# A change to a kernel

A Trainium2 kernel in raw Bass. Each change is traced through the code before it is run; then its result is given, and at the end why.

## The inputs

From the reference program:

~~~python
D_MODEL = 1024
BATCH = 1
SEQ = 1024
DEPTH = 1
HEAD_DIM = 64
D_ATTN = D_MODEL // 2
N_HEADS = D_ATTN // HEAD_DIM
DILATED_GROUPS = ((128, 1), (512, 4), (2048, 16))
N_GROUPS = len(DILATED_GROUPS)
N_QKV = 3 * N_GROUPS * N_HEADS * HEAD_DIM
D_HYENA = D_MODEL // 2
HYENA_ORDER = 2
FILTER_EMB = 33
FILTER_WIDTH = 64
DECAY_TARGET = 1e-2
FAST_DECAY_PCT = 0.3
SLOW_DECAY_PCT = 1.5
N_IN = N_QKV + D_ATTN + 3 * D_HYENA + D_HYENA + 2 * D_MODEL
DEEPNORM_ALPHA = (2 * DEPTH) ** 0.25
DEEPNORM_BETA = (8 * DEPTH) ** -0.25
LN_EPS = 1e-5
D_MIX = D_MODEL
SSM_WIDTH = D_MIX // 2
SSM_GROUP = 16
SSM_GROUPS = SSM_WIDTH // SSM_GROUP
SSM_STATE = 64
MLA_HEADS = 4
QK_NOPE = 128
QK_ROPE = 64
QK_DIM = QK_NOPE + QK_ROPE
V_HEAD = 128
MLA_WIDTH = MLA_HEADS * V_HEAD
Q_LORA = 256
KV_LORA = 128
PLE_DIM = 256
ROPE_THETA = 10000.0
Q_BLOCK = 128
RMS_EPS = 1e-6
DT_MIN = 1e-3
DT_MAX = 1e-1
MAX_POS_OFFSET = 4096
DEEPNORM_ALPHA_2 = (2 * DEPTH) ** 0.25
D_IN = sum(IN_SPLITS)
def setup_inputs(seed=0):
    out = dict(first_inputs(seed))
    for name, value in second_inputs(seed + 1).items():
        if name != "x":
            out[name + "_2"] = value
    return out
def setup_inputs(seed=0):
    import zlib
    import numpy as np
    out = dict(_drawn_inputs(seed))
    spreads = {}
    factors = {'b_ada': 4.304,
     'b_in': 5.459,
     'conv_b': 4.704,
     'filt_bias': 3.695,
     'b_out': 8.0,
     'ln_b': 5.656,
     'ln_emb_b_2': 2.901,
     'a_re_2': 64.0,
     'a_im_2': 64.0,
     'log_dt_2': 64.0,
     'b_re_2': 64.0,
     'b_im_2': 64.0,
     'c_re_2': 64.0,
     'c_im_2': 64.0,
     'w_glu_2': 7.655,
     'b_glu_2': 64.0,
     'q_norm_g_2': 8.0,
     'kv_norm_g_2': 8.0,
     'ln_b_2': 2.841}
    for name, (base, spread) in spreads.items():
        noise = np.random.default_rng([zlib.crc32(name.encode()), seed]).standard_normal(out[name].shape)
        drawn = base * np.exp(spread * noise) if base else spread * noise
        out[name] = __import__('jax').numpy.asarray(drawn.astype(out[name].dtype))
    for name, factor in factors.items():
        out[name] = (out[name] * factor).astype(out[name].dtype)
    return out
~~~

## The kernel

This version passes the check below. Parts that the changes do not touch are left out, as marked.

~~~python
import math
from contextlib import ExitStack
import numpy as np
import concourse.bass as bass
from concourse import mybir
fp32 = mybir.dt.float32
fp32r = mybir.dt.float32r
i32 = mybir.dt.int32
ALU = mybir.AluOpType
ACT = mybir.ActivationFunctionType
AX = mybir.AxisListType
P = 128
ARENA = 53200
S = 1024
D = 1024
KT = D // P
NT = S // P
HD = 64
CH = 512
# ... lines 20 to 50 left out
def shape_constants():
# ... lines 52 to 62 left out
    times = np.stack([-t[:, 0], -t[back, 0]])
    times[1, 0] = -1e4
# ... lines 65 to 73 left out
        same = np.abs(key[:, :P] - q)
# ... lines 75 to 80 left out
class Count:
    def __init__(self, sem):
        self.sem, self.n = sem, 0
    def by(self, ins):
        self.n += 1
        return ins.then_inc(self.sem, 1)
class Kernel:
    def __init__(self, nc, io):
        self.nc, self.io = nc, io
# ... lines 90 to 92 left out
        self.PS = self.ctx.enter_context(nc.psum_tensor("banks", [P, 8, 512], fp32))
# ... lines 94 to 99 left out
    def at(self, off, *dims):
        assert off + int(np.prod(dims)) <= ARENA, (off, dims)
        return self.shaped(self.A[:, off:off + int(np.prod(dims))], dims)
    def part(self, name, off, *dims):
# ... lines 104 to 128 left out
def bcast_rows(ap1d, n=P):
    return ap1d.partition_broadcast(n)
TILES = 10
IDENT = 0
# ... lines 133 to 135 left out
GATE = MODT + 16
# ... lines 137 to 140 left out
HT = 1408
# ... lines 142 to 145 left out
HT_HI = 42368
SLOT = [HT + 8192 + 4096 * i for i in range(8)]
assert SLOT[7] + 4096 == HT_HI
UB = HT_HI + 8192
MERGED, WRING = SLOT[5], SLOT[7]
# ... lines 151 to 155 left out
def reduced_sine_argument(nc, link, out, x, k, quarter=0.0, signal=None):
# ... lines 157 to 168 left out
def front(K):
    nc, io, PS = K.nc, K.io, K.PS
    flat = lambda banks: banks.rearrange("p a b -> p (a b)")
    tile = lambda slot, i, n=1: K.at(SLOT[slot] + CH * i, n * CH)
    def two(a, b):
        (sa, i), (sb, j) = a, b
        first, step = SLOT[sa] + CH * i, SLOT[sb] + CH * j - SLOT[sa] - CH * i
        assert step >= CH and first + 2 * step <= ARENA
        return K.A[:, first:first + 2 * step].rearrange("p (t c) -> p t c", t=2)[:, :, 0:CH]
    both = lambda slot, i: K.at(SLOT[slot] + CH * i, 2, CH)
# ... lines 179 to 194 stand in the diff
    assert o <= UB
    o = UB
    ub = K.at(o, S); o += S
    w4_late, delta, bias_late, tcol = K.at(o, CH), K.at(o + CH, CH), K.at(o + 2 * CH, CH), K.at(o + 3 * CH, 16)
# ... lines 199 to 205 stand in the diff
    pair_dest = [K.at(MERGED + S * t, S) for t in range(8)] + [K.at(V2, S), K.at(GAT, S)]
    w = io["w_in"][0].rearrange("(k p) n -> p k n", p=P)
    gate_rows = nc.dram_tensor("gate_rows", (1, D), fp32, kind="Internal").ap()
    spilled = nc.dram_tensor("filter_spectra", (2, P, 8 * CH), fp32, kind="Internal").ap()
    T_ALL = 16 + TILES
    X1, X2, GHY = 4, 8, 12
# ... lines 212 to 227 left out
    with ExitStack() as ctx:
        s = lambda n: K.sem("fr_" + n)
        zero_ready, row0_in, row1_in, small_in, gate_in, bias_in, filt_in, decay_in = (
            s(n) for n in ("zero", "row0_in", "row1_in", "small_in", "gate_in", "bias_in", "filt_in", "decay_in"))
        x_in, wada_in, mat_in, w_in = [s(f"x_in{i}") for i in range(4)], [s(f"wada_in{i}") for i in range(6)], [s(f"mat_in{n}") for n in range(8)], [s(f"w_in{b}") for b in range(2)]
# ... lines 233 to 241 stand in the diff
        y_ready = s("y")
        block = ctx.enter_context(nc.Block())
# ... lines 244 to 252 stand in the diff
            def load_matrix(name, l):
                sp.dma_start(mats[:, l, :], io[name][l]).then_inc(mat_in[l], 16)
            sp.dma_start(ident, io["ident"]).then_inc(row1_in, 16)
            sp.dma_start(posT[0:66, :], io["posT"]).then_inc(small_in, 16)
# ... lines 257 to 293 stand in the diff
            for l in range(8):
# ... lines 295 to 309 stand in the diff
            sp.dma_start(K.branches[1], K.at(SLOT[1], 4 * S)).then_inc(K.yhy_out, 16)
        @block.gpsimd
        def _(pool):
# ... lines 313 to 332 stand in the diff
            groups = ((f_ready, 0), (hs_ready, 0), (f_ready, 8), (hs_ready, 8), (z_taken, 0), (iv_ready, 0), (z_taken, 8), (iv_ready, 8))
# ... lines 334 to 338 left out
            def network(layer):
                if layer:
                    pe.wait_ge(fn_sin, layer)
                else:
                    pe.wait_ge(small_in, 16 * 7)
                n = 66 if layer == 0 else P
                src = posT if layer == 0 else hA
                for h in range(2):
                    last = nc.tensor.matmul(PS[:, h, :], wf[0:n, layer, :], src[0:n, h * 512:(h + 1) * 512], start=True, stop=True)
                last.then_inc(fn_mm, 1)
            def filter_rows(stage, t):
# ... lines 350 to 355 stand in the diff
                    last = nc.tensor.matmul(PS[:, 4 + 2 * (t % 2) + d, :], h3[HD * d:HD * d + HD, t * P:(t + 1) * P], w4[a][HD * d:HD * d + HD, :],
                                            start=True, stop=(d == 1 or t > 0))
# ... lines 358 to 373 stand in the diff
                pe.wait_ge(ready, done // 8 * 3 + LEAF_STEP[l])
                bank_free(g, l)
                ins = leaf_inputs(l, base, first)
# ... lines 377 to 381 left out
            def inverse(a, l):
# ... lines 383 to 385 left out
                H = spectrum(a, l)
# ... lines 387 to 397 left out
            def to_rows(T):
                pe.wait_ge(conv_done, T + 1)
# ... lines 400 to 407 stand in the diff
                    if T - 2 < X2:
                        pe.wait_ge(row_ready, T - 1)
                    elif T - 2 < GHY:
# ... lines 411 to 413 left out
                for h in range(2):
                    for k in range(KT):
                        if T == 0 and k % 2 == 0:
                            pe.wait_ge(h_rest, 4 * h + k // 2 + 1)
                        if h == 1 and k == 4 and 1 <= T <= X2:
# ... lines 419 to 507 stand in the diff
                    act.wait_ge(mod_done, 6)
                if stage == 1 and l == 0:
                    act.wait_ge(spill_out, 32)
                nc.scalar.copy(K.at(SLOT[1] + 2 * CH * l, 2 * CH), flat(PS[:, 4 + 2 * (l % 2):6 + 2 * (l % 2), :])).then_inc(hs_ready, 1)
            def round_weights(T):
                act.wait_ge(w_in[T % 2], 16 * (T // 2 + 1))
                nc.scalar.copy(w_parts[T % 2][0], w_slots[:, T % 2, :]).then_inc(w_hi, 1)
            def take_rows(T):
                act.wait_ge(t_done, T + 1)
                dst, c = (z_rows if T < X1 else x1_rows), T % 4
                if T == X1:
                    act.wait_ge(hs_mm, 16)
                for h in range(2):
                    last = nc.scalar.copy(dst[:, 4 * h:4 * h + 4, c * P:(c + 1) * P], PS[:, 2 * (T % 2) + h, :].rearrange("p (i c) -> p i c", c=P))
                last.then_inc(row_ready, 1)
# ... lines 523 to 529 stand in the diff
                bias = cols1[:, c:c + 1]
# ... lines 531 to 536 left out
                for h in range(2):
                    act.wait_ge(proj_mm, 2 * T + h + 1)
                    half = slice(h * 512, (h + 1) * 512)
                    src = PS[:, 2 * (T % 2) + h, :]
                    if T < GHY:
                        dst = ub if T < X2 else x2[:, T - X2, :]
# ... lines 543 to 545 left out
                    else:
                        t, dst = T - 16, pair_dest[T - 16][:, half]
                        if t in (1, 2, 4, 5, 7, 8):
                            src, dst = src.rearrange("p (n r) -> p r n", r=8), pair_dest[t].rearrange("p (r n) -> p r n", r=8)[:, :, 64 * h:64 * h + 64]
# ... lines 550 to 553 left out
            def take_inverse(a, l):
# ... lines 555 to 557 left out
                src, dst = PS[:, 4 + 2 * (l % 2):6 + 2 * (l % 2), :], inverse_tiles(l)
                if a == 0:
                    nc.scalar.copy(dst, src).then_inc(iv_ready, 1)
# ... lines 561 to 565 left out
            def network(layer):
                act.wait_ge(fn_arg, layer + 1)
                nc.scalar.activation(h3 if layer == 2 else hA, hA, ACT.Sin).then_inc(fn_sin, 1)
# ... lines 569 to 575 left out
            act.dma_start(rows[32:36, 1, :], io["b_glu_2"].rearrange("o (n p) -> (o n) p", p=P)).then_inc(row1_in, 16)
# ... lines 577 to 639 stand in the diff
            chain = Count(order)
            def link(ins, signal=None):
                signal = signal or chain
                signal.by(ins)
                dve.wait_ge(signal.sem, signal.n)
            arguments, rows_done, taken, products, convolved = Count(fn_arg), Count(f_ready), Count(z_taken), Count(prod), Count(conv_done)
            h_leaves, z_leaves = Count(hl_ready), Count(zl_ready)
            def axpy(out, a, scalar, b, op=ALU.add, signal=None):
                link(nc.vector.scalar_tensor_tensor(out, a, scalar, b, ALU.mult, op), signal)
# ... lines 649 to 651 left out
            def network(layer):
                dve.wait_ge(fn_mm, layer + 1)
                link(nc.vector.tensor_scalar(kk, flat(PS[:, 0:2, :]), mlpc[:, layer:layer + 1], mlpc[:, 3:4], ALU.add, ALU.mult))
# ... lines 655 to 668 stand in the diff
# ... lines 669 to 692 left out
            def convolve(T):
                dve.wait_ge(p_ready, T + 1)
                u = ub if T < X2 else x2[:, T - X2, :]
                src = flat(PS[:, 2 * (T % 2):2 * (T % 2) + 2, :])
                tap = lambda j: cols1[:, 72 + 12 * j + T:73 + 12 * j + T]
                link(nc.vector.tensor_tensor(u[:, 0:S:S - 1], u[:, 0:S:S - 1], edge[:, T, :], ALU.add))
                axpy(u[:, 1:S], src[:, 0:S - 1], tap(0), u[:, 1:S])
                axpy(u[:, 0:S - 1], src[:, 1:S], tap(2), u[:, 0:S - 1], ALU.add, convolved)
            def multiply(a, l):
                H = spectrum(a, l)
                hr, hi = H[:, 0, :], H[:, 1, :]
# ... lines 704 to 706 left out
                if a == 0 and l == 0:
                    dve.wait_ge(hs_ready, 16)
# ... lines 709 to 720 left out
            def recombine_cyclic(a):
# ... lines 722 to 727 left out
                even, odd, twist = two((4, 4), (4, 6)), two((4, 5), (4, 7)), two((4, 0), (6, 2))
                link(nc.vector.tensor_tensor(two((6, 4), (6, 6)), even, both(4, 2), ALU.subtract))
# ... lines 730 to 742 stand in the diff
                                      (tile(3, 4), tile(6, 0), tile(3, 1), ALU.add), (tile(6, 0), tile(3, 1), tile(6, 0), ALU.subtract)):
                    link(nc.vector.tensor_tensor(out, a, b, op))
                axpy(two((6, 3), (6, 7)), two((3, 4), (6, 0)), R2 * C8, two((4, 7), (6, 7)))
# ... lines 746 to 790 stand in the diff
            link(nc.vector.tensor_tensor(hyc, taps[1], b_hy, ALU.mult))
            link(nc.vector.tensor_tensor(hyc, hyc, cols1[:, 108:120], ALU.add))
# ... lines 793 to 832 stand in the diff
            split_rows()
            cyclic(z_leaves)
            convolve(9)
# ... lines 836 to 845 left out
            for c in range(4):
                blocks = lambda v: v.rearrange("p (a b) -> p a b", b=P)
                yc = K.at(SLOT[6], 8, CH)[:, :, c * P:(c + 1) * P]
                dve.wait_ge(p_ready, GHY + c + 1)
# ... lines 850 to 867 left out
def dilated_attention(K):
    nc, io, PS = K.nc, K.io, K.PS
# ... lines 870 to 882 left out
    BIAS = V2 + S
    bias = K.at(BIAS, 2, 1536)
# ... lines 885 to 898 left out
    hT, cols1, ident = K.at(HT, KT, S), K.at(COLS1, N_COLS1), K.at(IDENT, P)
# ... lines 900 to 937 left out
    with ExitStack() as ctx:
# ... lines 939 to 950 left out
        def _(sp):
            def load(kind, T):
                if kind == "w":
                    if T >= TILES + 2:
                        sp.wait_ge(proj_mm, projected(T - 2))
                    c0 = tile_column(T) * P
                    sp.dma_start(w_slots[:, T % 2, :].rearrange("p (k n) -> p k n", n=P), w[:, :, c0:c0 + P]).then_inc(w_in[T % 2], 16)
# ... lines 958 to 962 left out
            for h in range(2):
                sp.dma_start(bias[:, h, :], io["dist"]).then_inc(dist_in, 16)
# ... lines 965 to 975 left out
            for k in range(KT):
                sp.dma_start(K.at(WOUT + k * D, D), wout[:, k, :]).then_inc(K.wout_in[k], 16)
            for n, v in enumerate((io["b_out"][0], io["ln_g"][0], io["ln_b"][0], io["ln_emb_g_2"], io["ln_emb_b_2"])):
                sp.dma_start(K.at(VECS + n * D, D), bcast_rows(v)).then_inc(K.vec_in, 16)
        @block.gpsimd
        def _(pool):
            def rest(kind, T):
                pool.wait_ge(w_hi, turn(kind, T))
                hi, lo = (w_parts if kind == "w" else wy_parts)[T % 2]
                raw = (w_slots if kind == "w" else wy_slots)[:, T % 2, :]
                nc.gpsimd.tensor_tensor(lo, raw, hi.bitcast(fp32), ALU.subtract).then_inc(w_rest, 1)
# ... lines 987 to 1008 left out
        def _(pe):
# ... lines 1010 to 1028 left out
            def scores(j, u):
                U = UNITS * j + u
# ... lines 1031 to 1055 left out
            def values(j, u):
                U = UNITS * j + u
# ... lines 1058 to 1128 left out
        def _(act):
            def round_weights(T):
                act.wait_ge(w_in[T % 2], 16 * ((T - TILES - 1) // 2 + 1))
                nc.scalar.copy(w_parts[T % 2][0], w_slots[:, T % 2, :]).then_inc(w_hi, 1)
# ... lines 1133 to 1153 left out
            def exponentials(j, u):
                U = UNITS * j + u
# ... lines 1156 to 1240 left out
        def _(dve):
            chain = Count(order)
            diff, weighed, outputs = Count(comb_d), Count(wts_ready), Count(y_ready)
            def link(ins, signal=chain):
                signal.by(ins)
                dve.wait_ge(signal.sem, signal.n)
            def take_scores(j, u):
                U = UNITS * j + u
# ... lines 1249 to 1264 left out
            def take_probabilities(j, u):
                U = UNITS * j + u
# ... lines 1267 to 1344 left out
        self.nc, self.dve, self.link, self.stat, self.var, self.std = nc, dve, link, stat, var_signal, std_sem
    def __call__(self, row, gamma, beta, final=None):
# ... lines 1347 to 1357 left out
    nc, io, PS = K.nc, K.io, K.PS
# ... lines 1359 to 1362 left out
    gate, merged, ident = K.at(GATE, D), K.at(MERGED, KT, S), K.at(IDENT, P)
# ... lines 1364 to 1368 left out
        x_in, mm, t_read, x_used, order = [s("x_in0"), s("x_in1")], s("mm"), s("t_read"), s("x_used"), s("order")
        var, std, row_ready, tr, tr_taken, gated = s("var"), s("std"), s("row"), s("tr"), s("tr_taken"), s("gated")
# ... lines 1371 to 1411 left out
            def take_columns(r):
                for g in range(2):
                    n = 2 * r + g
                    act.wait_ge(tr, n + 1)
                    nc.scalar.copy(x2T[:, 4 * g:4 * g + 4, r:S:8], PS[:, 4 + n % 4, :].rearrange("p (a b) -> p a b", b=P)).then_inc(tr_taken, 1)
# ... lines 1417 to 1426 left out
            def link(ins, signal=chain):
                signal.by(ins)
                dve.wait_ge(signal.sem, signal.n)
# ... lines 1430 to 1448 left out
TC = 8
NCH = S // TC
def s5_states(K):
    nc, io, PS = K.nc, K.io, K.PS
    ident, cols2, x2T = K.at(IDENT, P), K.at(COLS2, 64), K.at(X2T, KT, S)
# ... lines 1454 to 1458 left out
    M, U = K.at(S5M, 2, 16, P), K.at(S5U, 2, 16, P)
# ... lines 1460 to 1479 left out
    K.x2_rows = nc.dram_tensor("x2_rows", (P, NT * D), fp32, kind="Internal").ap()
# ... lines 1481 to 1619 left out
            def link(ins, signal=chain):
                signal.by(ins)
                dve.wait_ge(signal.sem, signal.n)
# ... lines 1623 to 1753 left out
    nc, io, PS = K.nc, K.io, K.PS
    ident, cols2, x2T = K.at(IDENT, P), K.at(COLS2, 64), K.at(X2T, KT, S)
# ... lines 1756 to 1782 left out
        rows_ready, l_tr, l_taken, sig_used = s("rows"), s("l_tr"), s("l_taken"), s("sig_used")
# ... lines 1784 to 1850 left out
            def round_weights(T):
                act.wait_ge(w_in[T % 2], 16 * (T // 2 + 1))
                nc.scalar.copy(w_parts[T % 2][0], w_slots[:, T % 2, :]).then_inc(w_hi, 1)
# ... lines 1854 to 1857 left out
            def take_projection(n):
                T, h = n // 2, n % 2
                if h == 0 and 1 <= T < 7:
                    round_weights(T + 1)
                act.wait_ge(proj_mm, n + 1)
                dst = (ysT if T < 4 else gmT)[:, T % 4, h * 512:(h + 1) * 512]
                nc.scalar.activation(dst, PS[:, 4 + h, :], ACT.Silu).then_inc(proj_ready, 1)
# ... lines 1865 to 1888 left out
            def link(ins, signal=chain):
                signal.by(ins)
                dve.wait_ge(signal.sem, signal.n)
# ... lines 1892 to 1933 left out
    nc, io, PS = K.nc, K.io, K.PS
    ident = K.at(IDENT, P)
# ... lines 1936 to 2071 left out
            def link(ins, signal=chain):
                signal.by(ins)
                dve.wait_ge(signal.sem, signal.n)
# ... lines 2075 to 2124 left out
    nc, io, PS = K.nc, K.io, K.PS
    ident = K.at(IDENT, P)
# ... lines 2127 to 2145 left out
        p_tr, p_taken, mix, u_ready, ut, u_hi, u_rest, pg, pp, sig, pp_used, var, std, row_ready = (s(n) for n in (
            "p_tr", "p_taken", "mix", "u", "ut", "u_hi", "u_rest", "pg", "pp", "sig", "pp_used", "var", "std", "row"))
# ... lines 2148 to 2254 left out
            def link(ins, signal=chain):
                signal.by(ins)
                dve.wait_ge(signal.sem, signal.n)
# ... lines 2258 to 2288 left out
    K = Kernel(nc, io)
# ... lines 2290 to 2309 left out
    arrays, io = {}, {}
# ... lines 2311 to 2313 left out
        io[name] = nc.dram_tensor(f"in_{name}", a.shape, mybir.dt.from_np(a.dtype), kind="ExternalInput").ap()
# ... lines 2315 to 2318 left out
~~~

## The check

Each version is built for the chip and then run in the instruction-level simulator with its race detector on. The run must end, and the outputs must be finite and agree with the reference within bounds. A version can fail by a data race, a semaphore race, a deadlock, NaN or inf, wrong values, a read of memory that it has not written, or a refusal by the build. The simulator fills memory that was never written with NaN and refuses most reads of bytes that still belong to an earlier tile.

## Change 1, to the kernel above

~~~diff
--- before.py
+++ after.py
@@ -179,16 +179,15 @@
     ident, cols1, cols2, modT, gate = K.at(IDENT, P), K.at(COLS1, N_COLS1), K.at(COLS2, 64), K.at(MODT, 16), K.at(GATE, D)
     mlpc, hyc, edge, mcol, one = K.at(MLPC, 4), K.at(HYC, 12), K.at(HYC + 12, 12, 2), K.at(MCOL, 1), K.at(ONE, 1)
     hT = K.at(HT, KT, S)
-    wada = [K.at(place, KT, 512) for place in (SLOT[3], SLOT[4], HT, HT + 4096, SLOT[1], SLOT[2])]
+    wada = [K.at(place, KT, 512) for place in (SLOT[3], SLOT[4], SLOT[1], SLOT[2], SLOT[1], SLOT[2])]
     mats = K.at(SLOT[0], 8, 512)
     posT, hA, kk = (K.at(SLOT[5] + S * n, S) for n in range(3))
-    xr = K.at(SLOT[6], NT, D)
+    xr = [K.at(SLOT[6], 4, D), K.at(SLOT[0], 4, D)]
     late = K.at(SLOT[5] + 4 * CH, 2, 2, CH)
-    gate_row, gate_bias = K.at(SLOT[5] + 4 * CH, D), K.at(SLOT[5] + 6 * CH, D)
+    gate_row, gate_bias = K.at(SLOT[5] + 4 * CH, CH), K.at(SLOT[5] + 6 * CH, D)
     o = HT_HI
-    mod = K.at(o, 2 * D); o += 2 * D
-    early = K.at(o, 4, 2, CH); o += 8 * CH
-    w4_first, bias_first = K.at(o, CH), K.at(o + CH, CH); o += 2 * CH
+    mod = K.at(o, D); o += D
+    w4_first, bias_first = K.at(SLOT[5], CH), K.at(SLOT[5] + CH, CH)
     wf = K.at(o, 3, P); o += 3 * P
     rows = K.at(o, 2, P); o += 2 * P
     stats, mv, rstd, nmr = K.at(o, NT, 12), K.at(o + 96, NT, 2), K.at(o + 112, NT), K.at(o + 120, NT); o += 128
@@ -199,7 +198,7 @@
     w4, bias_rows, h3 = [w4_late, w4_first], [bias_late, bias_first], gate
     z_rows, x1_rows = K.at(SLOT[6], NT, CH), K.at(SLOT[5], NT, CH)
     x2 = K.at(SLOT[1], 4, S)
-    ghy = [K.at(UB, S)] + [K.at(SLOT[0] + S * n, S) for n in range(3)]
+    ghy = [K.at(UB, S), K.at(UB + S, S), K.at(SLOT[0], S), K.at(SLOT[0] + S, S)]
     w_slots = K.at(WRING, 2, KT * P)
     w_parts = K.w_parts = [(K.part(f"fr_w{j}_hi", WRING + (2 + j) * KT * P, KT * P), K.part(f"fr_w{j}_rest", WRING + j * KT * P, KT * P)) for j in range(2)]
     K.h_parts = [(K.part(f"h{c}_hi", HT_HI + 2 * S * c, 2, S), K.part(f"h{c}_rest", HT + 2 * S * c, 2, S)) for c in range(KT // 2)]
@@ -233,9 +232,9 @@
         spill_out, h1_in = s("spill_out"), s("h1_in")
         order, rows_tr, rows_ready = s("order"), s("rows_tr"), s("rows_ready")
         fn_mm, fn_arg, fn_sin = s("fn_mm"), s("fn_arg"), s("fn_sin")
-        var, std, nmr_ready, norm_d, norm_a = s("var"), s("std"), s("nmr"), s("norm_d"), s("norm_a")
+        var, std, nmr_ready, norm_a = s("var"), s("std"), s("nmr"), s("norm_a")
         mod_done, mod_taken, col_done, modT_ready, gate_out, hyc_ready = s("mod_done"), s("mod_taken"), s("col"), s("modT"), s("gate_out"), s("hyc")
-        tr_done, hT_ready, h_hi, h_rest = s("tr"), s("hT"), s("h_hi"), s("h_rest")
+        tr_done, xt_taken, hT_ready, h_hi, h_rest = s("tr"), s("xt"), s("hT"), s("h_hi"), s("h_rest")
         f_mm, dec_ready, f_ready, hl_ready, hs_mm, hs_ready = s("f_mm"), s("dec"), s("f_ready"), s("hl"), s("hs_mm"), s("hs")
         zl_ready, zs_mm, z_taken, prod, iv_mm, iv_ready, z1_ready = s("zl"), s("zs_mm"), s("z_taken"), s("prod"), s("iv_mm"), s("iv"), s("z1")
         w_hi, w_rest, proj_mm, p_ready, conv_done, t_done, row_ready = s("w_hi"), s("w_rest"), s("proj"), s("p"), s("conv"), s("t"), s("row")
@@ -244,9 +243,7 @@
         @block.sync
         def _(sp):
             def load_w(T):
-                if T < 2:
-                    sp.wait_ge(tr_done, 16)
-                else:
+                if T >= 2:
                     sp.wait_ge(proj_mm, 2 * (T - 1))
                 c0 = tile_column(T) * P
                 sp.dma_start(w_slots[:, T % 2, :].rearrange("p (k n) -> p k n", n=P), w[:, :, c0:c0 + P]).then_inc(w_in[T % 2], 16)
@@ -257,37 +254,40 @@
             sp.wait_ge(zero_ready, 1)
             sp.dma_start(wf[0:33, 0, 0:HD], io["filt_w1"][0]).then_inc(small_in, 16)
             sp.dma_start(wf[33:66, 0, HD:P], io["filt_w1"][0]).then_inc(small_in, 16)
-            sp.dma_start(delta, bcast_rows(io["deltas"])).then_inc(decay_in, 16)
-            sp.dma_start(tcol, io["times"]).then_inc(decay_in, 16)
-            for i in range(4):
-                sp.dma_start(xr[:, 2 * i:2 * i + 2, :], io["x"][0, 2 * i * P:(2 * i + 2) * P, :].rearrange("(a p) n -> p a n", p=P)).then_inc(x_in[i], 16)
             for n, name in ((1, "filt_w2"), (2, "filt_w3")):
                 for d in range(2):
                     sp.dma_start(wf[HD * d:HD * d + HD, n, HD * d:HD * d + HD], io[name][0]).then_inc(small_in, 16)
+            for i in range(4):
+                sp.dma_start(xr[i // 2][:, i % 2 * 2:i % 2 * 2 + 2, :], io["x"][0, 2 * i * P:(2 * i + 2) * P, :].rearrange("(a p) n -> p a n", p=P)).then_inc(x_in[i], 16)
             sp.dma_start(rows[0:72, 0, :], io["b_in"].rearrange("o (n p) -> (o n) p", p=P)).then_inc(row0_in, 16)
             sp.dma_start(rows[72:108, 0, :], io["conv_w"].rearrange("o t (n p) -> (o t n) p", p=P)).then_inc(row0_in, 16)
             sp.dma_start(rows[108:120, 0, :], io["conv_b"].rearrange("o (n p) -> (o n) p", p=P)).then_inc(row0_in, 16)
-            for a in (1, 0):
+            sp.dma_start(delta, bcast_rows(io["deltas"])).then_inc(decay_in, 16)
+            sp.dma_start(tcol, io["times"]).then_inc(decay_in, 16)
+            load_w(0)
+            load_w(1)
+            def load_filter(a):
                 for d in range(2):
                     c0 = a * 1024 + d * CH
                     sp.dma_start(w4[a][HD * d:HD * d + HD, :], io["filt_w4"][0, :, c0:c0 + CH]).then_inc(filt_in, 16)
                 sp.dma_start(bias_rows[a][0:1, :], io["filt_bias"][0, a:a + 1, :]).then_inc(filt_in, 16)
+            load_filter(0)
+            sp.wait_ge(fn_sin, 3)
+            sp.dma_start(gate_bias[0:1, :], io["b_ada"][0:1, 2 * D:3 * D]).then_inc(bias_in, 16)
+            load_filter(1)
+            sp.wait_ge(tr_done, 16)
             for l in range(8):
                 load_matrix("fwd", l)
-            load_w(0)
-            load_w(1)
-            sp.wait_ge(f_ready, 8)
-            sp.dma_start(gate_bias[0:1, :], io["b_ada"][0:1, 2 * D:3 * D]).then_inc(bias_in, 16)
             load_w(2)
             sp.wait_ge(mod_taken, 6)
-            sp.dma_start(gate_rows, gate_row[0:1, :]).then_inc(gate_out, 16)
-            for T in range(3, 6):
+            for e in range(2):
+                sp.dma_start(gate_rows[0:1, e * CH:(e + 1) * CH], gate_row[64 * e:64 * e + 1, :]).then_inc(gate_out, 16)
+            for T in range(3, 8):
                 load_w(T)
-            sp.wait_ge(gate_out, 16)
+            sp.wait_ge(gate_out, 32)
             sp.wait_ge(f_ready, 16)
             sp.dma_start(gate, bcast_rows(gate_rows[0])).then_inc(gate_in, 16)
-            for T in range(6, 8):
-                load_w(T)
+            load_w(8)
             for l in range(8):
                 sp.wait_ge(zs_mm, l + 1)
                 load_matrix("inv", l)
@@ -295,15 +295,16 @@
                 sp.wait_ge(iv_mm, l + 1)
                 load_matrix("fwd", l)
             sp.dma_start(K.at(SLOT[2], 8 * CH), spilled[0]).then_inc(h1_in, 16)
-            for T in range(8, 13):
+            for T in range(9, 13):
                 load_w(T)
             sp.wait_ge(z1_ready, 1)
             sp.dma_start(K.at(SLOT[5], 8 * CH), spilled[1]).then_inc(h1_in, 16)
             load_w(13)
+            load_w(14)
             for l in range(8):
                 sp.wait_ge(zs_mm, 8 + l + 1)
                 load_matrix("inv", l)
-            for T in range(14, T_ALL + 1):
+            for T in range(15, T_ALL + 1):
                 load_w(T)
             sp.wait_ge(gate_in, 16)
             sp.wait_ge(y_ready, 4)
@@ -313,20 +314,25 @@
             nc.gpsimd.memset(rows[:, :, :], 0.0)
             nc.gpsimd.memset(wf[:, :, :], 0.0).then_inc(zero_ready, 1)
             wa = io["w_ada"][0].rearrange("(k p) n -> p k n", p=P)
-            for i in range(6):
+            def load_chunk(i):
                 pool.dma_start(wada[i], wa[:, :, i * 512:(i + 1) * 512]).then_inc(wada_in[i], 16)
+            for i in range(4):
+                load_chunk(i)
             def rest(T):
                 hi, lo = w_parts[T % 2]
                 pool.wait_ge(w_hi, T + 1)
                 nc.gpsimd.tensor_tensor(lo, w_slots[:, T % 2, :], hi.bitcast(fp32), ALU.subtract).then_inc(w_rest, 1)
             rest(0)
             rest(1)
-            pool.wait_ge(hs_ready, 4)
-            pool.dma_start(spilled[0], K.at(SLOT[1], 8 * CH)).then_inc(spill_out, 16)
-            rest(2)
-            pool.wait_ge(hs_ready, 8)
-            pool.dma_start(spilled[1], K.at(SLOT[2], 8 * CH)).then_inc(spill_out, 16)
-            for T in range(3, T_ALL + 1):
+            pool.wait_ge(mod_done, 4)
+            load_chunk(4)
+            load_chunk(5)
+            for T in range(2, 5):
+                rest(T)
+            for n in range(2):
+                pool.wait_ge(hs_ready, 4 * (n + 1))
+                pool.dma_start(spilled[n], K.at(SLOT[1 + n], 8 * CH)).then_inc(spill_out, 16)
+            for T in range(5, T_ALL + 1):
                 rest(T)
         @block.tensor
         def _(pe):
@@ -350,6 +356,7 @@
                 g, a = 2 * stage, 1 - stage
                 if stage == 0 and t == 0:
                     pe.wait_ge(fn_sin, 3)
+                    pe.wait_ge(xt_taken, 16)
                     pe.wait_ge(filt_in, 16 * 6)
                 bank_free(g, t)
                 for d in range(2):
@@ -358,16 +365,31 @@
                 if t == 0:
                     last = nc.tensor.matmul(PS[:, 4, :], ident[0:1, :], bias_rows[a][0:1, :], start=False, stop=True)
                 last.then_inc(f_mm, 1)
-            def modulation(i):
-                pe.wait_ge(wada_in[i], 16)
-                if i >= 2:
-                    pe.wait_ge(mod_taken, i - 1)
-                if i >= 4:
+            def modulation(pair):
+                chunks = [2 * pair, 2 * pair + 1]
+                for i in chunks:
+                    pe.wait_ge(wada_in[i], 16)
+                if pair:
+                    pe.wait_ge(mod_taken, 2 * pair)
+                if pair == 2:
+                    pe.wait_ge(modT_ready, 1)
                     pe.wait_ge(bias_in, 16)
-                    nc.tensor.matmul(PS[0:1, 2 + i % 2, :], one[0:1, 0:1], gate_bias[0:1, (i - 4) * 512:(i - 3) * 512], start=True, stop=False)
+                    for e in range(2):
+                        nc.tensor.matmul(PS[64 * e:64 * e + 1, 2 + e, :], one[0:1, 0:1], gate_bias[0:1, e * 512:(e + 1) * 512], start=True, stop=False)
                 for k in range(KT):
-                    last = nc.tensor.matmul(PS[0:1, 2 + i % 2, :], cols2[:, 39 + k:40 + k], wada[i][:, k, :], start=(k == 0 and i < 4), stop=(k == KT - 1))
-                last.then_inc(mod_done, 1)
+                    for e, i in enumerate(chunks):
+                        last = nc.tensor.matmul(PS[64 * e:64 * e + 1, 2 + e, :], cols2[:, 39 + k:40 + k], wada[i][:, k, :],
+                                                start=(k == 0 and pair < 2), stop=(k == KT - 1))
+                        if k == KT - 1:
+                            last.then_inc(mod_done, 1)
+            def x_columns(h):
+                pe.wait_ge(norm_a, 4 * (h + 1))
+                for n in range(8 * h, 8 * h + 8):
+                    if n >= 3:
+                        pe.wait_ge(xt_taken, n - 2)
+                    for i in range(4):
+                        last = nc.tensor.transpose(PS[:, 4 + n % 3, i * P:(i + 1) * P], xr[h][:, i, n % 8 * P:(n % 8 + 1) * P], ident)
+                    last.then_inc(tr_done, 1)
             def forward(g, l, base, first, ready, mm, loads):
                 done = groups[g][1]
                 pe.wait_ge(mat_in[l], 16 * loads)
@@ -400,8 +422,10 @@
                 for i in range(NT):
                     last = nc.tensor.transpose(PS[:, 2 * (T % 2) + i // 4, i % 4 * P:(i % 4 + 1) * P], ub[:, i * P:(i + 1) * P], ident)
                 last.then_inc(t_done, 1)
-            def project(T, rows_too=False):
+            def project(T, filter_stage=None):
                 pe.wait_ge(w_rest, T + 1)
+                if T == 0:
+                    pe.wait_ge(fn_arg, 3)
                 if T == 1:
                     pe.wait_ge(mod_taken, 6)
                 if T >= 2:
@@ -419,89 +443,87 @@
                             to_rows(T - 1)
                         last = split_product(nc, PS[:, 2 * (T % 2) + h, :], tuple(v[:, k * P:(k + 1) * P] for v in w_parts[T % 2]),
                                              tuple(v[:, k % 2, h * 512:(h + 1) * 512] for v in K.h_parts[k // 2]), k == 0, k == KT - 1)
-                        if rows_too and h == 0:
-                            filter_rows(1, k)
+                        if filter_stage is not None and h == 0:
+                            filter_rows(filter_stage, k)
                     last.then_inc(proj_mm, 1)
             pe.wait_ge(row1_in, 16 * 16)
             nc.tensor.transpose(PS[:, 7, 128:256], rows[:, 1, :], ident).then_inc(rows_tr, 1)
             pe.wait_ge(rows_ready, 1)
             network(0)
+            network(1)
             modulation(0)
-            network(1)
-            modulation(1)
+            x_columns(0)
             pe.wait_ge(row0_in, 16 * 3)
             nc.tensor.transpose(PS[:, 7, 0:128], rows[:, 0, :], ident).then_inc(rows_tr, 1)
             network(2)
-            modulation(2)
-            modulation(3)
-            pe.wait_ge(rows_ready, 2)
-            filter_rows(0, 0)
-            filter_rows(0, 1)
+            modulation(1)
             pe.wait_ge(mod_taken, 4)
             for k in range(16):
-                last = nc.tensor.matmul(PS[:, 0, k:k + 1], mod[0:1, k * P:(k + 1) * P], one[0:1, 0:1], start=True, stop=True)
-            last.then_inc(col_done, 1)
-            for t in range(2, 8):
-                filter_rows(0, t)
-            pe.wait_ge(norm_d, 4)
-            pe.wait_ge(norm_a, 4)
-            for n in range(16):
-                k, h = n // 2, n % 2
-                if n >= 4:
-                    pe.wait_ge(hT_ready, n - 3)
-                elif n == 3:
-                    pe.wait_ge(modT_ready, 1)
-                for i in range(4):
-                    last = nc.tensor.transpose(PS[:, (n + 1) % 4, i * P:(i + 1) * P], xr[:, 4 * h + i, k * P:(k + 1) * P], ident)
-                last.then_inc(tr_done, 1)
-            pe.wait_ge(hT_ready, 16)
+                e, c0 = k // 4 % 2, k // 8 * 512 + k % 4 * P
+                last = nc.tensor.matmul(PS[:, 2 + e, k:k + 1], mod[64 * e:64 * e + 1, c0:c0 + P], one[64 * e:64 * e + 1, 0:1], start=True, stop=True)
+                if k in (11, 15):
+                    last.then_inc(col_done, 1)
+            x_columns(1)
             project(0)
-            modulation(4)
-            modulation(5)
-            for l in range(4):
+            modulation(2)
+            project(1, 0)
+            project(2)
+            project(3)
+            for l in range(8):
                 forward(1, l, 3, 5, hl_ready, hs_mm, 1)
-            project(1)
-            for l in range(4, 8):
-                forward(1, l, 3, 5, hl_ready, hs_mm, 1)
-            project(2, True)
-            project(3)
-            project(4)
+            project(4, 1)
             for l in range(8):
                 forward(3, l, 3, 5, hl_ready, hs_mm, 1)
             project(5)
+            project(6)
             for l in range(8):
                 forward(4, l, 6, 3, zl_ready, zs_mm, 1)
             for l in range(8):
                 inverse(0, l)
-            for T in range(6, GHY):
+            for T in range(7, GHY + 1):
                 project(T)
             for l in range(8):
                 forward(6, l, 6, 3, zl_ready, zs_mm, 3)
-            project(GHY)
+            project(GHY + 1)
             for l in range(8):
                 inverse(1, l)
-            for T in range(GHY + 1, T_ALL):
+            for T in range(GHY + 2, T_ALL):
                 project(T)
         @block.scalar
         def _(act):
             def decays(stage, t):
-                n = 8 * stage + t
-                if n >= 6:
-                    act.wait_ge(f_ready, n - 1)
-                if n == 8:
-                    act.wait_ge(gate_out, 16)
-                dst = early[:, t] if n < 4 else late[:, t % 2]
+                if stage and t >= 2:
+                    act.wait_ge(f_ready, 7 + t)
+                if stage == 0 and t == 0:
+                    act.wait_ge(decay_in, 32)
+                    act.wait_ge(mod_done, 2)
+                if stage and t == 0:
+                    act.wait_ge(gate_out, 32)
+                dst = late[:, t % 2] if stage else two((3, t), (4, t))
                 for d in range(2):
                     last = nc.scalar.activation(dst[:, d, :], delta, ACT.Exp, scale=tcol[:, 8 * d + t:8 * d + t + 1])
                 last.then_inc(dec_ready, 1)
             def normalise(i):
-                nc.scalar.activation(xr[:, i, :], xr[:, i, :], ACT.Identity, bias=nmr[:, i:i + 1], scale=rstd[:, i:i + 1]).then_inc(norm_a, 1)
-            def modulation_row(i):
-                act.wait_ge(mod_done, i + 1)
-                dst = mod[0:1, i * 512:(i + 1) * 512] if i < 4 else gate_row[0:1, (i - 4) * 512:(i - 3) * 512]
-                if i == 4:
-                    act.wait_ge(f_ready, 8)
-                nc.scalar.copy(dst, PS[0:1, 2 + i % 2, :]).then_inc(mod_taken, 1)
+                nc.scalar.activation(xr[i // 4][:, i % 4, :], xr[i // 4][:, i % 4, :], ACT.Identity, bias=nmr[:, i:i + 1], scale=rstd[:, i:i + 1]).then_inc(norm_a, 1)
+            def modulation_rows(pair):
+                act.wait_ge(mod_done, 2 * pair + 2)
+                for e in range(2):
+                    dst = mod[64 * e:64 * e + 1, pair * 512:(pair + 1) * 512] if pair < 2 else gate_row[64 * e:64 * e + 1, :]
+                    nc.scalar.copy(dst, PS[64 * e:64 * e + 1, 2 + e, :]).then_inc(mod_taken, 1)
+            def deviations(h):
+                act.wait_ge(var, h + 1)
+                nc.scalar.activation(rstd[:, 4 * h:4 * h + 4], mv[:, 4 * h:4 * h + 4, 1], ACT.Sqrt).then_inc(std, 1)
+                act.wait_ge(nmr_ready, h + 1)
+                for i in range(4 * h, 4 * h + 4):
+                    normalise(i)
+            def take_columns(n):
+                act.wait_ge(tr_done, n + 1)
+                nc.scalar.copy(hT[:, n % 8, n // 8 * 512:(n // 8 + 1) * 512], PS[:, 4 + n % 3, :]).then_inc(xt_taken, 1)
+            def round_h(h):
+                for c in range(4):
+                    half = slice(h * 512, (h + 1) * 512)
+                    act.wait_ge(hT_ready, 4 * h + c + 1)
+                    nc.scalar.copy(K.h_parts[c][0][:, :, half], hT[:, 2 * c:2 * c + 2, half]).then_inc(h_hi, 1)
             def take_spectrum(stage, l):
                 act.wait_ge(hs_mm, 8 * stage + l + 1)
                 if stage == 0 and l == 0:
@@ -523,7 +545,7 @@
             def take_projection(T):
                 if T >= 1:
                     round_weights(T + 1)
-                if T == 2:
+                if T == 4:
                     for t in range(2, NT):
                         decays(1, t)
                 c = tile_column(T)
@@ -577,63 +599,49 @@
             act.dma_start(rows[36:38, 1, :], io["q_norm_g_2"].rearrange("o (n p) -> (o n) p", p=P)).then_inc(row1_in, 16)
             act.dma_start(rows[38:39, 1, :], io["kv_norm_g_2"]).then_inc(row1_in, 16)
             act.dma_start(rows[47:63, 1, :], io["b_ada"][:, 0:2 * D].rearrange("o (n p) -> (o n) p", p=P)).then_inc(row1_in, 16)
-            act.wait_ge(decay_in, 32)
-            for t in range(4):
+            network(0)
+            deviations(0)
+            modulation_rows(0)
+            for n in range(4):
+                take_columns(n)
+            network(1)
+            for n in range(4, 8):
+                take_columns(n)
+            decays(0, 0)
+            decays(0, 1)
+            deviations(1)
+            round_weights(0)
+            modulation_rows(1)
+            network(2)
+            round_weights(1)
+            for n in range(8, 16):
+                take_columns(n)
+            round_h(0)
+            round_h(1)
+            take_projection(0)
+            for t in range(2, 5):
                 decays(0, t)
-            network(0)
-            modulation_row(0)
-            network(1)
-            modulation_row(1)
-            network(2)
-            modulation_row(2)
-            modulation_row(3)
-            act.wait_ge(var, 1)
-            nc.scalar.activation(rstd, mv[:, :, 1], ACT.Sqrt).then_inc(std, 1)
-            decays(0, 4)
-            decays(0, 5)
-            act.wait_ge(nmr_ready, 1)
-            normalise(4)
-            normalise(5)
-            normalise(6)
-            decays(0, 6)
-            normalise(7)
-            decays(0, 7)
-            act.wait_ge(modT_ready, 1)
-            for n in range(16):
-                k, h = n // 2, n % 2
-                act.wait_ge(tr_done, n + 1)
-                nc.scalar.activation(hT[:, k, h * 512:(h + 1) * 512], PS[:, (n + 1) % 4, :], ACT.Identity,
-                                     bias=modT[:, k:k + 1], scale=modT[:, 8 + k:9 + k]).then_inc(hT_ready, 1)
-            act.wait_ge(hT_ready, 16)
-            act.wait_ge(f_ready, 8)
-            round_weights(0)
-            for h in range(2):
-                for c in range(4):
-                    half = slice(h * 512, (h + 1) * 512)
-                    nc.scalar.copy(K.h_parts[c][0][:, :, half], hT[:, 2 * c:2 * c + 2, half]).then_inc(h_hi, 1)
-            round_weights(1)
-            take_projection(0)
-            modulation_row(4)
-            modulation_row(5)
-            for l in range(4):
-                take_spectrum(0, l)
-            take_projection(1)
-            for l in range(4, 8):
+            modulation_rows(2)
+            for t in range(5, NT):
+                decays(0, t)
+            for T in range(1, 4):
+                take_projection(T)
+            for l in range(8):
                 take_spectrum(0, l)
             decays(1, 0)
             decays(1, 1)
-            for T in range(2, 5):
-                take_projection(T)
+            take_projection(4)
             for l in range(8):
                 take_spectrum(1, l)
             take_projection(5)
+            take_projection(6)
             for l in range(8):
                 take_inverse(0, l)
-            for T in range(6, GHY + 1):
+            for T in range(7, GHY + 2):
                 take_projection(T)
             for l in range(8):
                 take_inverse(1, l)
-            for T in range(GHY + 1, T_ALL):
+            for T in range(GHY + 2, T_ALL):
                 take_projection(T)
         @block.vector
         def _(dve):
@@ -655,14 +663,23 @@
                 reduced_sine_argument(nc, link, hA, kk, posT, signal=arguments)
             def statistics(i):
                 dve.wait_ge(x_in[i // 2], 16)
-                nc.vector.bn_stats(stats[:, i, 0:6], xr[:, i, 0:512])
-                link(nc.vector.bn_stats(stats[:, i, 6:12], xr[:, i, 512:1024]))
+                nc.vector.bn_stats(stats[:, i, 0:6], xr[i // 4][:, i % 4, 0:512])
+                link(nc.vector.bn_stats(stats[:, i, 6:12], xr[i // 4][:, i % 4, 512:1024]))
+            def variances(h):
+                for i in range(4 * h, 4 * h + 4):
+                    link(nc.vector.bn_aggr(mv[:, i, :], stats[:, i, :]))
+                link(nc.vector.tensor_scalar(mv[:, 4 * h:4 * h + 4, 1], mv[:, 4 * h:4 * h + 4, 1], 1e-5, None, ALU.add), variance)
+            def reciprocals(h):
+                part = slice(4 * h, 4 * h + 4)
+                dve.wait_ge(std, h + 1)
+                link(nc.vector.reciprocal(rstd[:, part], rstd[:, part]))
+                axpy(nmr[:, part], mv[:, part, 0], -1.0, rstd[:, part], ALU.mult, factors)
             def filter_rows(stage, t):
                 dve.wait_ge(f_mm, 8 * stage + t + 1)
                 dve.wait_ge(dec_ready, 8 * stage + t + 1)
-                if t == 0:
-                    dve.wait_ge(*((hs_mm, 8) if stage else (mod_done, 2)))
-                dec = early[:, t] if stage == 0 and t < 4 else late[:, t % 2]
+                if stage and t == 0:
+                    dve.wait_ge(hs_mm, 8)
+                dec = late[:, t % 2] if stage else two((3, t), (4, t))
                 link(nc.vector.tensor_tensor(two((3, t), (4, t)), PS[:, 4 + 2 * (t % 2):6 + 2 * (t % 2), :], dec, ALU.mult), rows_done)
             def fold_filter(stage):
                 total_and_difference(tile(3, 0, 8), tile(4, 0, 8))
@@ -730,13 +747,15 @@
                 link(nc.vector.tensor_tensor(even, even, both(4, 2), ALU.add))
                 axpy(two((6, 5), (6, 7)), twist, -R2, odd)
                 axpy(odd, twist, R2, odd)
-            def recombine_negacyclic(a):
+            def recombine_negacyclic(a, between=None):
                 dve.wait_ge(iv_ready, 8 * a + 8)
                 total_and_difference(tile(3, 0, 4), tile(3, 4, 4))
                 dr, di = two((3, 0), (3, 2)), two((3, 1), (3, 3))
                 axpy(both(6, 0), di, T8, dr)
                 axpy(di, dr, -T8, di)
                 total_and_difference(tile(3, 4, 2), tile(3, 6, 2))
+                if between:
+                    convolve(between)
                 for out, a, b, op in ((tile(3, 0), tile(6, 0), tile(3, 3), ALU.add), (tile(6, 0), tile(6, 0), tile(3, 3), ALU.subtract),
                                       (tile(3, 2), tile(3, 1), tile(6, 1), ALU.subtract), (tile(3, 1), tile(3, 1), tile(6, 1), ALU.add),
                                       (tile(3, 3), tile(3, 4), tile(3, 5), ALU.add), (tile(3, 5), tile(3, 5), tile(3, 4), ALU.subtract),
@@ -746,45 +765,41 @@
                 link(nc.vector.tensor_tensor(two((6, 0), (6, 4)), both(3, 6), two((4, 4), (6, 4)), ALU.add))
                 axpy(two((6, 1), (6, 5)), two((3, 0), (3, 2)), C8, two((4, 5), (6, 5)))
                 axpy(two((6, 2), (6, 6)), two((3, 3), (3, 5)), R2, two((4, 6), (6, 6)))
-            def h_rests(h):
-                for c in range(4):
-                    hi, lo = K.h_parts[c]
-                    half = slice(h * 512, (h + 1) * 512)
-                    dve.wait_ge(h_hi, 4 * h + c + 1)
-                    nc.vector.tensor_tensor(lo[:, :, half], hT[:, 2 * c:2 * c + 2, half], hi[:, :, half].bitcast(fp32), ALU.subtract).then_inc(h_rest, 1)
+            def modulate(n):
+                h, c = n // 4, n % 4
+                for k in range(2 * c, 2 * c + 2):
+                    v = hT[:, k, h * 512:(h + 1) * 512]
+                    ins = nc.vector.tensor_scalar(v, v, modT[:, 8 + k:9 + k], modT[:, k:k + 1], ALU.mult, ALU.add)
+                ins.then_inc(hT_ready, 1)
+            def rest_of_h(n):
+                h, c = n // 4, n % 4
+                hi, lo = K.h_parts[c]
+                half = slice(h * 512, (h + 1) * 512)
+                dve.wait_ge(h_hi, n + 1)
+                nc.vector.tensor_tensor(lo[:, :, half], hT[:, 2 * c:2 * c + 2, half], hi[:, :, half].bitcast(fp32), ALU.subtract).then_inc(h_rest, 1)
+            variance, factors = Count(var), Count(nmr_ready)
             ready = Count(rows_ready)
             nc.vector.memset(one, 1.0)
             dve.wait_ge(rows_tr, 1)
             nc.vector.tensor_copy(mlpc, PS[:, 7, 191:195])
             link(nc.vector.tensor_copy(cols2, PS[:, 7, 128:192]), ready)
-            network(0)
             statistics(0)
             statistics(1)
+            network(0)
+            statistics(2)
+            statistics(3)
+            variances(0)
+            statistics(4)
+            statistics(5)
+            reciprocals(0)
             network(1)
-            for i in range(2, 5):
-                statistics(i)
-            network(2)
-            for i in range(5, 8):
-                statistics(i)
-            for i in range(NT):
-                link(nc.vector.bn_aggr(mv[:, i, :], stats[:, i, :]))
-            link(nc.vector.tensor_scalar(mv[:, :, 1], mv[:, :, 1], 1e-5, None, ALU.add), Count(var))
+            statistics(6)
+            statistics(7)
+            variances(1)
             dve.wait_ge(rows_tr, 2)
             link(nc.vector.tensor_copy(cols1, PS[:, 7, 0:N_COLS1]), ready)
-            dve.wait_ge(std, 1)
-            link(nc.vector.reciprocal(rstd, rstd))
-            axpy(nmr, mv[:, :, 0], -1.0, rstd, ALU.mult, Count(nmr_ready))
-            for i in range(4):
-                nc.vector.tensor_scalar(xr[:, i, :], xr[:, i, :], mv[:, i, 0:1], rstd[:, i:i + 1], ALU.subtract, ALU.mult).then_inc(norm_d, 1)
-            filter_rows(0, 0)
-            filter_rows(0, 1)
-            dve.wait_ge(col_done, 1)
-            link(nc.vector.tensor_tensor(modT, PS[:, 0, 0:16], cols2[:, 47:63], ALU.add))
-            link(nc.vector.tensor_scalar(modT[:, 8:16], modT[:, 8:16], 1.0, None, ALU.add), Count(modT_ready))
-            for t in range(2, NT):
-                filter_rows(0, t)
-            fold_filter(0)
-            h_rests(0)
+            reciprocals(1)
+            network(2)
             b_hy, taps = cols1[:, COL_HY // P:COL_HY // P + 12], [cols1[:, 72 + 12 * j:84 + 12 * j] for j in range(3)]
             axpy(edge[:, :, 0], taps[0], -1.0, b_hy, ALU.mult)
             axpy(edge[:, :, 1], taps[2], -1.0, b_hy, ALU.mult)
@@ -793,40 +808,53 @@
             link(nc.vector.tensor_tensor(hyc, hyc, edge[:, :, 0], ALU.subtract))
             link(nc.vector.tensor_tensor(hyc, hyc, edge[:, :, 1], ALU.subtract), Count(hyc_ready))
             link(nc.vector.tensor_scalar(mcol, ident[:, 0:1], 1.0, None, ALU.subtract))
-            h_rests(1)
+            dve.wait_ge(col_done, 2)
+            for k in range(0, 16, 4):
+                link(nc.vector.tensor_tensor(modT[:, k:k + 4], PS[:, 2 + k // 4 % 2, k:k + 4], cols2[:, 47 + k:51 + k], ALU.add))
+            link(nc.vector.tensor_scalar(modT[:, 8:16], modT[:, 8:16], 1.0, None, ALU.add), Count(modT_ready))
+            dve.wait_ge(xt_taken, 8)
+            modulate(0)
+            for n in range(1, 8):
+                if n == 4:
+                    dve.wait_ge(xt_taken, 16)
+                modulate(n)
+                rest_of_h(n - 1)
+            rest_of_h(7)
+            convolve(0)
+            for t in range(NT):
+                filter_rows(0, t)
+            convolve(1)
+            fold_filter(0)
+            convolve(2)
             total_and_difference(tile(4, 0, 4), tile(4, 4, 4))
             cyclic(h_leaves)
             cyclic_b(h_leaves)
             negacyclic(3)
             negacyclic_leaves(3, 5, h_leaves)
-            convolve(0)
-            convolve(1)
+            convolve(3)
             for t in range(NT):
                 filter_rows(1, t)
+            convolve(4)
             fold_filter(1)
-            convolve(2)
             total_and_difference(tile(4, 0, 4), tile(4, 4, 4))
             cyclic(h_leaves)
             cyclic_b(h_leaves)
-            convolve(3)
             negacyclic(3)
             negacyclic_leaves(3, 5, h_leaves)
-            convolve(4)
             dve.wait_ge(row_ready, 4)
             dve.wait_ge(hs_mm, 12)
             split_rows()
             cyclic(z_leaves)
             cyclic_b(z_leaves)
             negacyclic(6)
+            convolve(5)
             dve.wait_ge(hs_mm, 16)
             negacyclic_leaves(6, 3, z_leaves)
-            convolve(5)
+            convolve(6)
             for l in range(8):
                 multiply(0, l)
             recombine_cyclic(0)
-            convolve(6)
-            recombine_negacyclic(0)
-            convolve(7)
+            recombine_negacyclic(0, 7)
             dve.wait_ge(row_ready, 8)
             link(nc.vector.tensor_tensor(tile(6, 0, 8), tile(6, 0, 8), tile(5, 0, 8), ALU.mult), Count(z1_ready))
             convolve(8)
~~~

### Trace

1. The hunks, in order.
- Layout: `wada` moves to SLOT 3, 4, 1, 2, 1, 2. `xr` becomes two 4-row tiles in SLOT 6 and SLOT 0. `gate_row` and `mod` halve and use partitions 0 and 64. `early` goes. `w4_first`/`bias_first` go to SLOT 5.
- `ghy[1]` moves to UB+S, `ghy[2..3]` to SLOT 0.
- Semaphores: `norm_d` out, `xt_taken` in.
- sync: loads reordered, `load_w(0/1)` lose their wait, `gate_out` now reaches 32.
- gpsimd: four chunks, then two after `mod_done` 4; spills follow `rest(4)`.
- tensor: paired `modulation`, `x_columns` in banks 4 to 6, filter rows inside project(1) and project(4), later projections moved earlier.
- scalar and vector: matching orders; modulation applied on VectorE; `recombine_negacyclic` gains a convolve inside.

2. Addresses. HT is 1408, SLOT[0] 9600, SLOT[1] 13696, SLOT[3] 21888, SLOT[5] 30080, SLOT[6] 34176, SLOT[7]=WRING 38272, HT_HI 42368, UB 50560. The old `xr` covered SLOT 6 and 7, so `load_w(0)` waited for `tr_done`. The new one ends at 38272, and the ring starts there, so the dropped wait is not needed. `xr[1]` in SLOT 0 meets `mats`, whose first load follows `sp.wait_ge(tr_done, 16)`. Closed.

3. SLOT 5. posT 30080, hA 31104, kk 32128 to 33152. `w4_first`/`bias_first` cover 30080 to 31104, inside posT, which is scratch in all three networks. `load_filter(1)` follows `fn_sin` 3, and that follows `fn_arg` 3. `gate_bias` starts at 33152, clear of kk. `gate_row` at 32128 is written by ScalarE after its `network(2)`. `late` overlaps both; decays(1,0) waits for `gate_out` 32, which needs both gate copies, hence both bias matmuls. Closed.

4. Paired modulation. Outputs are `PS[64*e:64*e+1, 2+e, :]`: partitions 0 and 64, legal column tiles, one bank each. `mod_done` rises by two per pair and `modulation_rows` waits for 2, 4, 6. Pair 1 waits for `mod_taken` 2, pair 2 for 4. In pair 2 the bias matmul starts the group and k=0 has start False. Chunks 4 and 5 reuse SLOT 1 and 2 after `mod_done` 4. Closed.

5. Columns of `mod`. k=0 gives e=0, c0=0; k=5 gives e=1, c0=128; k=11 gives e=0, c0=896; k=15 gives e=1, c0=896. Chunk k//4 is row e of pair k//8, so this matches. The operands start at partitions 0 and 64, two row tiles. The Trainium skill's PSUM page warns that different row tiles may not write one bank at once; here e=0 writes bank 2 and e=1 bank 3. The increments at k=11 and 15 end each row tile, and VectorE waits for 2. It reads k=0,4,8,12 from banks 2,3,2,3. Pair 2 rewrites those banks only after `modT_ready`. Closed.

6. x columns. n uses bank 4+n%3; n=3 waits for `xt_taken` 1, n=8 for 6, n=15 for 13, each the reader of n-3. `take_columns` writes `hT[:, n%8, half n//8]`, matching `xr[h]`. The filter rows take banks 4 to 7: `xt_taken` 16 covers 4 to 6. Bank 7 lost `pe.wait_ge(rows_ready, 2)`. Is the cols1 read still ordered? project(0) waits for `h_rest`, whose producers follow `link(... cols1 ..., ready)` on VectorE. Closed.

7. Startup cycle. PE: network 0, 1 (`fn_sin` 1), modulation(0), x_columns(0) (`norm_a` 4). VectorE reaches variances(0) after network(0); ScalarE does sqrt; reciprocals(0) follows `std` 1. ScalarE's network(1) sits between takes 3 and 4 and needs only PE work before x_columns. deviations(1) needs variances(1), before VectorE's `rows_tr` 2 wait. That transpose follows x_columns(0), whose eight takes precede deviations(1). network(2) and modulation(1) then run. No cycle.

8. h parts. `round_h` writes hi parts over mod, wf, rows and stats (42368 onwards). `hT_ready` follows `modT_ready`, hence `col_done`, and all 16 columns have been taken, so rstd and nmr are spent. `modulate` increments only on its second instruction; VectorE is strict FIFO by the skill, so the first is covered. `rest_of_h(n-1)` waits for `h_hi` n, so its in-place write follows ScalarE's read, and the modulate result is ordered through ScalarE. Closed.

9. Stage 0 filter. decays(0,t) write SLOT 3 and 4 tiles after `mod_done` 2, when chunks 0 and 1 are read. VectorE multiplies in place after `dec_ready` t+1. project(1,0) needs `mod_taken` 6; ScalarE gives it after project(0) and decays 2 to 4, which wait on nothing from PE. VectorE's convolve(0) needs only `take_projection(0)`. Then filter rows, convolve(1), and to_rows(1) in project(2) follow in step.

10. Stage 1. `take_projection(4)` gives decays t=2..7 with waits `f_ready` 9..14. Before them, round_weights(5) needs load_w(5), which needs `proj_mm` 8, project(3). PE's project(4,1) feeds the rows; convolve(3) precedes them and to_rows(3) comes in h=1. `take_rows(4)` waits for `hs_mm` 16, and forward(3) precedes project(5). The pool's spills need `hs_ready` 8, which precedes project(4), and rest(5) follows. Spectrum writes of stage 1 wait for `spill_out` 32.

11. Middle. project(6) needs convolve(5), which follows `hs_mm` 12 and `row_ready` 4. load_w(7) needs project(5), load_w(8) project(6); round_weights(8) in take_projection(7) is fed. convolve(7) inside `recombine_negacyclic(0, 7)` needs project(7), after inverse(0), and take_projection(7), after the inverse takes that VectorE has already waited for; to_rows(6) needs convolve(6), done. Closed.

12. Late part. load_w(13) follows `z1_ready`; load_w(14) needs project(12), now before forward(6), so round_weights(14) in take_projection(13) is fed before `take_inverse(1)`. `ghy[1]` 51584 to 52608 covers w4_late and delta, whose last reads are in stage 1; `ghy[2..3]` in SLOT 0 are written at T=14 and 15, after inverse(1). Projects 12 and 13 now come ahead of forward(6) and inverse(1); does a wait on convolve(10) or convolve(11) close a cycle? The waits of the `elif T - 2 < GHY` branch and VectorE lines 836 to 845 are left out, so this cannot be decided; nothing printed puts either convolve behind a multiply of the second pass.

13. Gate path. The two halves go to `gate_rows` from partitions 0 and 64; the broadcast waits for 32 and for `f_ready` 16, so h3, which shares `gate`, is spent. Closed.

14. Weighing. No printed step gives a fault. The riskiest new accesses are the in-place h parts over `mod` and the statistics, closed by `act.wait_ge(hT_ready, 4 * h + c + 1)`. What remains is a possible cycle through unseen lines in step 12. The forecast is that the version passes.

Verdict before the run: it passes the check (chance of passing: 77 in 100).

### Result

The version passed the check.

## Why change 1 passed

A near version failed with a data race:

~~~text
PsumBankConflict: PSUM bank conflict (core 0): PE WRITE(banks) and the earlier PE WRITE(banks) both use PSUM bank 2, partitions 0-31, and nothing orders them: the earlier instruction is PE instruction #76 and engine PE is only synchronized with PE instructions through #72. PSUM collision: two Tensor Engine matmuls from different row tiles (stationary operands at SBUF partitions 0 and 64, tiling mode 32x128) write the same PSUM bank quadrant (partitions 0-127 and 0-127) without ordering. The PE array runs different row tiles of one tiling mode concurrently; on trn2 this is NRT error 1004 (PSUM_COLLISION) at 4 or more fp32 columns per matmul and silently wrong sums at 1-2 columns.
[cut]
~~~

From that version to this one (the hunks that bear on the fault; 4 others are left out):

~~~diff
--- before.py
+++ after.py
@@ -461,6 +461,7 @@
             for k in range(16):
                 e, c0 = k // 4 % 2, k // 8 * 512 + k % 4 * P
-                last = nc.tensor.matmul(PS[:, 2, k:k + 1], mod[64 * e:64 * e + 1, c0:c0 + P], one[64 * e:64 * e + 1, 0:1], start=True, stop=True)
-            last.then_inc(col_done, 1)
+                last = nc.tensor.matmul(PS[:, 2 + e, k:k + 1], mod[64 * e:64 * e + 1, c0:c0 + P], one[64 * e:64 * e + 1, 0:1], start=True, stop=True)
+                if k in (11, 15):
+                    last.then_inc(col_done, 1)
             x_columns(1)
             project(0)
@@ -808,6 +809,7 @@
             link(nc.vector.tensor_tensor(hyc, hyc, edge[:, :, 1], ALU.subtract), Count(hyc_ready))
             link(nc.vector.tensor_scalar(mcol, ident[:, 0:1], 1.0, None, ALU.subtract))
-            dve.wait_ge(col_done, 1)
-            link(nc.vector.tensor_tensor(modT, PS[:, 2, 0:16], cols2[:, 47:63], ALU.add))
+            dve.wait_ge(col_done, 2)
+            for k in range(0, 16, 4):
+                link(nc.vector.tensor_tensor(modT[:, k:k + 4], PS[:, 2 + k // 4 % 2, k:k + 4], cols2[:, 47 + k:51 + k], ALU.add))
             link(nc.vector.tensor_scalar(modT[:, 8:16], modT[:, 8:16], 1.0, None, ALU.add), Count(modT_ready))
             dve.wait_ge(xt_taken, 8)
~~~

The sixteen small matmuls that turn `mod` into columns could most easily have broken. With the halves on partitions 0 and 64, `mod[64 * e:64 * e + 1, ...]` and `one[64 * e:64 * e + 1, 0:1]` put them in different row tiles, and issue order does not keep those apart.

The rule, stated by both the message and the PSUM page, is that different row tiles of one tiling mode may not write one PSUM bank quadrant unordered. `PS[:, 2 + e, k:k + 1]` obeys it: partition 0 writes bank 2, partition 64 writes bank 3.

The near version wrote `PS[:, 2, k:k + 1]` for both. Its message names bank 2 and stationary operands at partitions 0 and 64; the exact k values of the pair are not named, but likely they sit at a switch of e. Each matmul writes one column, the case the message calls silently wrong sums on trn2.

Completion was made to follow the split. `if k in (11, 15)` signals the last matmul of each row tile, `dve.wait_ge(col_done, 2)` waits for both, and four additions read `PS[:, 2 + k // 4 % 2, k:k + 4]` from banks 2, 3, 2, 3. Pair 2 rewrites those banks only after `pe.wait_ge(modT_ready, 1)`.

The trace in hindsight. The forecast was right. Step 5 decided it: it cited the row-tile warning and found banks 2 and 3.

Step 7 is false in "needs only PE work before x_columns": ScalarE's `network(1)` waits `act.wait_ge(fn_arg, layer + 1)`, value 2, raised by VectorE after `reciprocals(0)`. No cycle follows, since `std` 1 comes earlier on ScalarE.

Step 14 is false in "in-place h parts over `mod`": the hi parts lie over `mod` from 42368, while the rests are the in-place ones, over `hT` from 1408. It also ranked these above the column matmuls, where the near version failed.

Step 12 left a cycle open on left-out lines; the passing run settles that there is none in the simulator.

To carry over. When a small-K matmul's operands move to another start partition, give each row tile of one tiling mode its own PSUM bank or its own quadrants of a bank, or order their writes, and check that the completion signal covers the last matmul of every row tile.
